# A change to a kernel

A Trainium2 kernel in Tile. Each change is traced through the code before it is run; then its result is given, and at the end why.

## The inputs

From the reference program:

~~~python
D_MODEL = 1024
BATCH = 1
SEQ = 512
DEPTH = 2
N_MIXERS = 2
N_GLA_LAYERS = (DEPTH + 1) // 2
N_SWA_LAYERS = DEPTH // 2
GLA_HEADS = 4
GLA_DK = D_MODEL // 2
GLA_DV = D_MODEL
GLA_HK = GLA_DK // GLA_HEADS
GLA_HV = GLA_DV // GLA_HEADS
GLA_GATE_RANK = 16
GLA_GATE_NORMALIZER = 16.0
GLA_CHUNK = 64
GLA_IN = 2 * GLA_DK + 2 * GLA_DV + GLA_GATE_RANK
SWA_HEAD_DIM = 64
SWA_Q_HEADS = D_MODEL // SWA_HEAD_DIM
SWA_GROUP = 8
SWA_KV_HEADS = SWA_Q_HEADS // SWA_GROUP
SWA_WINDOW = 128
SWA_BLOCK = SWA_WINDOW
SWA_IN = (SWA_Q_HEADS + 2 * SWA_KV_HEADS) * SWA_HEAD_DIM
D_FF = 4 * D_MODEL
NORM_EPS = 1e-6
DEPTH_2 = 1
CONV_CH = D_MODEL
CONV_WIDTH = 31
N_HEADS = 16
HEAD_DIM = 64
ATTN_DIM = N_HEADS * HEAD_DIM
DILATION_GROUPS = ((128, 1), (512, 4), (2048, 16))
ATTN_BLOCK = 128
D_FF_2 = 2816
FFN_CONV_WIDTH = 3
EPS = 1e-6
SPLITS = (2 * CONV_CH, 2 * CONV_CH + ATTN_DIM, 2 * CONV_CH + 2 * ATTN_DIM, 2 * CONV_CH + 3 * ATTN_DIM)
_drawn_inputs = setup_inputs
def setup_inputs(seed=0):
    out = dict(first_inputs(seed))
    for name, value in second_inputs(seed + 1).items():
        if name != "x":
            out[name + "_2"] = value
    return out
def setup_inputs(seed=0):
    import zlib
    import numpy as np
    out = dict(_drawn_inputs(seed))
    spreads = {}
    factors = {'gla_b_gate_up': 8.0,
     'swa_sinks': 7.848,
     'gate_b_2': 8.0,
     'conv_b_2': 8.0,
     'conv_norm_g_2': 3.541,
     'q_norm_g_2': 8.0,
     'k_norm_g_2': 8.0,
     'ffn_conv_b_2': 7.807}
    for name, (base, spread) in spreads.items():
        noise = np.random.default_rng([zlib.crc32(name.encode()), seed]).standard_normal(out[name].shape)
        drawn = base * np.exp(spread * noise) if base else spread * noise
        out[name] = __import__('jax').numpy.asarray(drawn.astype(out[name].dtype))
    for name, factor in factors.items():
        out[name] = (out[name] * factor).astype(out[name].dtype)
    return out
~~~

## The kernel

This version passes the check below. Parts that the changes do not touch are left out, as marked.

~~~python
# ... lines 1 to 5 stand in the diff
from concourse._compat import with_exitstack
F32 = mybir.dt.float32
F32R = mybir.dt.float32r
AF = mybir.ActivationFunctionType
ALU = mybir.AluOpType
AX = mybir.AxisListType
PSUM = bass.MemoryType.PSUM
P = 128
D = 1024
T = 512
NB = T // P
# ... lines 17 to 19 left out
FULL = (0, T)
HALVES = ((0, T // 2), (T // 2, T))
C_ID, C_UL, C_M, C_SWA, C_SEL, C_DIL, C_LNC = 0, 128, 384, 512, 768, 1024, 1536
# ... lines 23 to 28 left out
    same = (i // 64) == (j // 64)
# ... lines 30 to 45 left out
        self.chunks, self.run, self.ticks = chunks, run, ticks
class Task:
    def __init__(self, gen, rate):
        self.gen, self.rate, self.credit = gen, rate, 0.0
        self.done = False
    def step(self):
        try:
            next(self.gen)
        except StopIteration:
            self.done = True
    def drain(self):
# ... lines 57 to 63 stand in the diff
        def pool(name, bufs, **kw):
            return ctx.enter_context(tc.tile_pool(name=name, bufs=bufs, **kw))
        self.const = pool("const", 1)
        self.sml = pool("sml", 2)
        self.stage = pool("stage", self.N_ST)
        self.work = pool("work", self.N_T)
        self.halo = pool("halo", self.N_H)
# ... lines 71 to 73 left out
        self.items = []
        self.tasks = []
        self.pieces = deque()
        self.stages = deque()
        self.quota = 0.0
# ... lines 79 to 84 stand in the diff
    def t(self, pool, shape, tag, dt=F32, bufs=None):
        kw = {} if bufs is None else {"bufs": bufs}
        return pool.tile(shape, dt, tag=tag, name=self.name(tag), **kw)
    def w(self, dt=F32):
        return self.work.tile([P, T], dt, tag="w", name=self.name("w"))
    def small(self, n, tag):
        return self.t(self.sml, [P, n], tag)
    def pair(self):
        return (self.w(F32R), self.w(F32R))
    def acc(self):
        return self.t(self.mm, [P, T], "acc")
    def ps(self):
        return self.t(self.aux, [P, T], "aux")
# ... lines 98 to 103 stand in the diff
        for i, (w, k0, nk, c0) in enumerate(specs):
            at = 0
            while at < nk:
                kt = min(KU, nk - at)
                it.chunks.append((w, k0 + at * P, c0, kt, at, i))
                at += kt
        self.items.append(it)
        return it
    def plan(self):
        for it in self.items:
# ... lines 114 to 120 left out
    def stage_in(self):
        if not self.stages:
            return
        st = self.stages.popleft()
        w, k0, c0, kt, at, i = st["ch"]
# ... lines 126 to 128 left out
    def piece(self):
        it, st, a, b = self.pieces.popleft()
        w, k0, c0, kt, at, i = st["ch"]
        hi, lo = self.pair()
        n = (b - a) * 256
# ... lines 134 to 140 stand in the diff
        it.left -= 1
        if b == kt:
            self.stage_in()
    def pump(self, w=1.0):
        self.quota += w * self.per_tick
        while self.quota >= 1 and self.pieces and self.pieces[0][0] is self.next:
            self.quota -= 1
            self.piece()
    def task(self, gen, rate=1.0):
        t = Task(gen, rate)
        self.tasks.append(t)
        return t
    def tick(self, w=1.0):
        for t in list(self.tasks):
            t.credit += w * t.rate
            while t.credit >= 1 and not t.done:
                t.credit -= 1
                t.step()
        self.tasks = [t for t in self.tasks if not t.done]
    def go(self):
        for i, it in enumerate(self.items):
# ... lines 162 to 168 left out
    def mmF(self, ps, w, i, s, xs, seg, ks=range(8), first=True, last=True):
        a, b = seg
        todo = []
        c = slice(s * P, s * P + P)
        for k in ks:
# ... lines 174 to 180 stand in the diff
        for k in ks:
# ... lines 182 to 188 stand in the diff
        f = (seg[1] - seg[0]) / T * len(ks) / 8
        self.pump(f)
        evac(n, ps, seg)
        self.tick(f)
    def tileT(self, w, i, xs, b, evac, ks=range(8)):
        ps = self.acc()[:, :256]
        self.mmT(ps, w, i, xs, b, ks)
        f = 0.5 * len(ks) / 8
        self.pump(f)
        evac(b, ps)
        self.tick(f)
    def itemsF(self, w, c0, nt, xs, evac, k0=0, nk=8):
        for n in range(0, nt, 2):
            def run(wt, n=n):
# ... lines 203 to 239 stand in the diff
        self.nc.vector.tensor_scalar(out=v[:, :n], in0=src, scalar1=scale, scalar2=EPS, op0=ALU.mult, op1=ALU.add)
# ... lines 241 to 254 stand in the diff
    nc = B.nc
    const = B.const
    cst = const.tile([P, C_DIL], F32, tag="cst", name="cst")
    nc.sync.dma_start(out=cst[:, :P], in_=I["consts"][:, 0:P])
    B.ident = ident = cst[:, C_ID:C_ID + P]
    B.ones = const.tile([P, 1], F32, tag="ones", name="ones")
    nc.vector.memset(B.ones, 1.0)
    B.mhalf = const.tile([P, 32], F32, tag="mhalf", name="mhalf")
    nc.gpsimd.memset(B.mhalf, -0.5)
    xT = const.tile([P, 8, T], F32, tag="xT", name="xT")
    cols = {}
    def vec_group(items, tag, eng):
        st = B.w()
        at = 0
        for key, ap in items:
# ... lines 270 to 273 left out
        ps = B.ps()
# ... lines 275 to 277 left out
        for key, ap in items:
# ... lines 279 to 287 left out
    def params2():
# ... lines 289 to 292 left out
        fw = I["ffn_conv_w_2"][0].rearrange("k (t p) -> (k t) p", p=P)
        vec_group([("fwA", fw[0:88])], "vec5", nc.sync)
        vec_group([("fwB", fw[88:132])], "vec6", nc.sync)
    gcol = lambda name, l: cols[name][:, 8 * l:8 * l + 8]
# ... lines 297 to 330 stand in the diff
        ex, qk, vs, sgs = {}, {}, {}, {}
        def start_block(b):
            blk = slice(b * P, (b + 1) * P)
            ss = B.small(2, "xss")
            for hf in range(2):
                x = S["x"][b][hf]
                pt = B.ps()
                for j in range(4):
                    nc.tensor.transpose(pt[:, j * P:(j + 1) * P], x[:, j * P:(j + 1) * P], ident)
                nc.vector.tensor_copy(xT[:, hf * 4:hf * 4 + 4, blk], pt.rearrange("p (j q) -> p j q", j=4))
                for j in range(hf * 4, hf * 4 + 4):
                    hi, lo = xs[j]
                    split_scaled(hi[:, blk], lo[:, blk], xT[:, j, blk], gcol("mix_pre", 0)[:, j:j + 1])
            for hf in range(2):
                q = B.w()
                nc.scalar.activation(out=q, in_=S["x"][b][hf], func=AF.Square, accum_out=ss[:, hf:hf + 1])
            nc.vector.tensor_tensor(out=ss[:, 0:1], in0=ss[:, 0:1], in1=ss[:, 1:2], op=ALU.add)
            B.rsqrt(st["r"][:, b:b + 1], ss[:, 0:1], 1.0 / D, 1)
        def ev_v(h):
            def f(b, ps):
                if b == 0:
                    vs[h] = [B.w(), B.w()]
                nc.scalar.activation(out=vs[h][b // 2][:, (b % 2) * 256:(b % 2) * 256 + 256], in_=ps, func=AF.Copy, scale=st["r"][:, b:b + 1])
            return f
        def ev_g(h):
            def f(b, ps):
                if b == 0:
                    sgs[h] = [B.w(), B.w()]
                sg = sgs[h][b // 2][:, (b % 2) * 256:(b % 2) * 256 + 256]
                if b == 0 and h == 0:
                    pass
                th = B.w()
                nc.scalar.activation(out=th[:, :256], in_=ps, func=AF.Tanh, scale=S["rh"][:, b:b + 1])
                nc.vector.scalar_tensor_tensor(out=th[:, :256], in0=th[:, :256], scalar=1.0, in1=ps, op0=ALU.add, op1=ALU.mult)
                nc.gpsimd.tensor_tensor(out=sg, in0=th[:, :256], in1=S["gnb"], op=ALU.mult)
# ... lines 366 to 376 stand in the diff
            setup2()
            B.tileT(wt, 1, xs, NB - 1, ev_g(0))
            st["R"] = B.w()
            B.bc_sbuf(st["R"], st["r"], FULL)
            lw = {}
            hi, lo = S["lw"]
# ... lines 383 to 425 left out
                nc.gpsimd.tensor_tensor(out=x, in0=x, in1=st["R"], op=ALU.mult)
# ... lines 427 to 443 left out
        def core(h):
# ... lines 445 to 507 left out
            for e in range(2):
# ... lines 509 to 511 left out
                hl = B.pair()
                B.split(hl[0], hl[1], pt)
                o.append(hl)
        def setup():
# ... lines 516 to 532 left out
        def setup2():
# ... lines 534 to 536 left out
            hi, lo = [B.w(F32R), B.w(F32R)], [B.w(F32R), B.w(F32R)]
# ... lines 538 to 558 left out
        kk = ev_k(0)
# ... lines 560 to 568 left out
            k2(n, ps, seg)
            if n == 0:
                launch(2)
# ... lines 572 to 606 stand in the diff
            nb = (seg[1] - seg[0]) // P
            c = B.small(2, "c")
# ... lines 609 to 616 stand in the diff
        us = [[] for _ in range(NCH)]
        def ev_up(ch):
            def f(n, ps, seg):
# ... lines 620 to 622 left out
                hi, lo = us[ch][n]
# ... lines 624 to 634 left out
        def ev_down(n, ps, seg):
            yw = S["yw"][n]
# ... lines 637 to 641 left out
        def down(ch):
            for c in range(0, 8, 4):
                def run(wt, c=c):
                    for n in range(4):
                        B.tileF(wt, n // 2, n % 2, us[ch], c + n, ev_first if ch == 0 else ev_down, ks=range(4))
                B.add([(w_down, ch * 512, 4, c * P), (w_down, ch * 512, 4, c * P + 256)], run, 2)
        def ev_last(n, ps, seg):
# ... lines 649 to 657 stand in the diff
            r2, r4, c = B.small(2, "r2"), B.small(2, "r4"), B.small(2, "c")
            r = st["r"][:, a // P:b // P]
            nc.vector.tensor_tensor(out=r2, in0=r, in1=r, op=ALU.mult)
            nc.vector.tensor_tensor(out=r4, in0=r2, in1=r2, op=ALU.mult)
# ... lines 662 to 670 left out
        uu = []
        r0 = (NCH - 2) * 512
        def run(wt):
            uu.extend(us[NCH - 2] + us[NCH - 1])
            for n in range(4):
# ... lines 676 to 683 stand in the diff
            self.queue, self.mid, self.stop = deque(), [], False
        def gen(self):
            while True:
                for m in self.mid:
                    m[0] += 1
                if self.mid and self.mid[0][0] >= self.l1 + self.l2:
                    self.stages[2](*self.mid.pop(0)[1:])
                for m in self.mid:
                    if m[0] == self.l1:
                        m[2] = self.stages[1](*m[1:])
                if self.queue:
                    q = self.queue.popleft()
                    self.mid.append([0, q, self.stages[0](q)])
                elif not self.mid and self.stop:
                    return
                yield
    def swa(st, o, w, sinks):
        xs = st["xs"]
        S = {}
        po = {}
        def t0(a):
# ... lines 705 to 732 stand in the diff
            for e in range(2):
                for kk in range(2):
# ... lines 735 to 741 stand in the diff
                nc.scalar.activation(out=v2(pt), in_=v2(pq), func=AF.Copy)
            else:
                nc.scalar.activation(out=pt, in_=pq, func=AF.Copy)
            return pt
        def t2(a, pt):
# ... lines 747 to 758 left out
            if b == NB - 1:
                hl = B.pair()
                B.split(hl[0], hl[1], po[j])
                o.append(hl)
        pipe = Pipe((t0, t1, t2), 4, 3)
        def setup():
            S["bq8"] = B.t(B.sml, [P, 8], "bq8", bufs=1)
# ... lines 766 to 779 stand in the diff
            S["v"] = B.w()
# ... lines 781 to 812 stand in the diff
        S = {}
        cv, o, tha, mb, ms, cs = {}, [], {}, {}, [], []
        po = {}
        def setup():
# ... lines 817 to 830 left out
        def t0(a):
            hp, b, q, k, v = a
            n = (b + 1) * P
            if b == 0:
                S["bias"] = []
                for e in range(2):
                    slope = 2.0 ** (-8.0 * (2 * hp + e + 1) / 16)
                    t = B.w()
                    nc.scalar.activation(out=t, in_=S["dil"], func=AF.Copy, scale=-slope)
# ... lines 840 to 849 stand in the diff
                    out=s[e][:, :n], in0=pp[e][:, :n], in1=S["bias"][e][:, T - n:], scale=1.0, scalar=-3.0e38, op0=ALU.add, op1=ALU.max, accum_out=mx[:, e:e + 1])
            nc.vector.tensor_scalar(out=mx, in0=mx, scalar1=-1.0, scalar2=None, op0=ALU.mult)
            for e in range(2):
# ... lines 853 to 859 stand in the diff
            n = (b + 1) * P
            pt = []
            for e in range(2):
                pq = B.ps()
# ... lines 864 to 869 left out
        def t2(a, pt):
# ... lines 871 to 877 left out
            if b == NB - 1:
                hl = B.pair()
                B.split(hl[0], hl[1], po[hp])
                o.append(hl)
        pipe = Pipe((t0, t1, t2), 2, 1)
        def ev_qkv(g, i):
            def f(b, ps):
                if (g, i) not in S:
                    S[g, i] = [B.w(), B.w()]
                dst = S[g, i][b // 2][:, (b % 2) * 256:(b % 2) * 256 + 256]
                nc.scalar.activation(out=dst, in_=ps, func=AF.Copy, scale=st["r"][:, b:b + 1])
                if i:
                    if (g, "ss") not in S:
                        S[g, "ss"] = B.small(32, "qss")
                    q = B.w()
                    nc.scalar.activation(out=q[:, :256], in_=dst, func=AF.Square)
                    c = (i - 1) * 16 + b * 4
                    nc.vector.tensor_reduce(out=S[g, "ss"][:, c:c + 4], in_=q[:, :256].rearrange("p (h d) -> p h d", d=64), axis=AX.X, op=ALU.add)
                if i == 2 and b == NB - 1:
                    B.task(prep(g), 1.0)
            return f
        def prep(g):
# ... lines 900 to 902 left out
            tr = {}
            for i in (1, 2):
                for hf in range(2):
                    t = S[g, i][hf].rearrange("p (c d) -> p c d", d=64)
                    c = (i - 1) * 16 + hf * 8
                    nc.vector.tensor_tensor(out=t, in0=t, in1=rs[:, c:c + 8].unsqueeze(2).to_broadcast([P, 8, 64]), op=ALU.mult)
            yield
            for s in range(2):
                for i in (1, 2):
                    pq = B.ps()
# ... lines 913 to 921 stand in the diff
                S["task"] = B.task(pipe.gen(), 1.0)
        def ev_gate(n, ps, seg):
            th = S["th", n] = B.w()
            nc.vector.tensor_tensor(out=th, in0=ps, in1=st["R"], op=ALU.mult)
            nc.scalar.activation(out=th, in_=th, func=AF.Tanh, scale=0.5)
        def ev_val(n, ps, seg):
            th = S["th", n]
            a = B.t(B.halo, [P, T + 32], "halo")
            nc.vector.memset(a[:, 0:30], 0.0)
            nc.vector.tensor_tensor(out=a[:, 30:30 + T], in0=ps, in1=st["R"], op=ALU.mult)
            nc.vector.scalar_tensor_tensor(out=a[:, 30:30 + T], in0=th, scalar=1.0, in1=a[:, 30:30 + T], op0=ALU.add, op1=ALU.mult)
# ... lines 933 to 944 stand in the diff
                j, a = S["convs"].popleft()
                c = cv[j] = B.w()
                nc.scalar.activation(out=c, in_=a[:, 30:30 + T], func=AF.Identity, scale=cwt[:, 30, j:j + 1], bias=cols["conv_b_2"][:, j:j + 1])
                for k in range(30):
# ... lines 949 to 955 stand in the diff
            r = B.t(B.sml, [P, NB], "cr", bufs=1)
            B.rsqrt(r, B.tok_sum(S["cacc"], FULL), 1.0 / D, NB)
            yield
            Rc = B.w()
            B.bc_sbuf(Rc, r, FULL)
            yield
            for j in range(8):
# ... lines 963 to 966 left out
                hl = B.pair()
# ... lines 968 to 973 left out
            nc.vector.tensor_tensor(out=t, in0=ps, in1=st["R"], op=ALU.mult)
# ... lines 975 to 977 left out
            nc.vector.tensor_tensor(out=t, in0=ps, in1=st["R"], op=ALU.mult)
# ... lines 979 to 981 left out
        def ev_ya(n, ps, seg):
            t = tha[n]
            nc.vector.scalar_tensor_tensor(out=t, in0=t, scalar=1.0, in1=ps, op0=ALU.add, op1=ALU.mult)
            nc.vector.scalar_tensor_tensor(out=t, in0=t, scalar=0.5, in1=mb[n], op0=ALU.mult, op1=ALU.add)
            hl = B.pair()
            B.split(hl[0], hl[1], t)
            ms.append(hl)
# ... lines 989 to 1000 stand in the diff
            B.rsqrt(nst["r"], B.tok_sum(nst["acc"], FULL), 1.0 / D, NB)
            yield
            nst["R"] = B.w()
            B.bc_sbuf(nst["R"], nst["r"], FULL)
        QKV = (4096, 2048, 3072)
# ... lines 1006 to 1013 stand in the diff
            if g:
                for i in range(3):
                    B.itemT(w, QKV[i] + 256 * g, xs, ev_qkv(g, i))
# ... lines 1017 to 1020 left out
        for n in range(0, 8, 2):
            def run(wt, n=n):
                for s in range(2):
                    B.tileF(wt, 0, s, xs, n + s, ev_gb)
                if n == 0:
                    pipe.stop = True
                    S["task"].drain()
                for s in range(2):
                    B.tileF(wt, 1, s, o, n + s, ev_yb)
                if n == 4:
                    S["conv"].drain()
# ... lines 1032 to 1034 left out
        def run_c(wt):
            S["cn"].drain()
# ... lines 1037 to 1042 left out
    def ffn2(st):
        xs = st["xs"]
        wu, wd = I["w_up_2"][0], I["w_down_2"][0]
        S = {}
# ... lines 1047 to 1061 left out
            nc.vector.tensor_tensor(out=y[:, 2:2 + T], in0=ps, in1=st["R"], op=ALU.mult)
# ... lines 1063 to 1072 left out
        def ev_val(n, ps, seg):
# ... lines 1074 to 1079 left out
            hl = B.pair()
# ... lines 1081 to 1086 left out
        def down(i0, n, last):
            for cp in range(2):
                def run(wt, cp=cp):
                    u = [us[i] for i in range(i0, i0 + n)]
                    for c in range(2):
                        def ev(b, ps, c=c):
                            o = xo[b][cp][:, c * 256:(c + 1) * 256]
                            nc.vector.tensor_tensor(out=o, in0=o, in1=ps, op=ALU.add)
                            if last:
                                cc = cp * 512 + c * 256
                                nc.sync.dma_start(out=out[0, b * P:(b + 1) * P, cc:cc + 256], in_=o)
# ... lines 1098 to 1100 left out
        chunks = [(0, 4), (4, 4), (8, 4), (12, 4), (16, 4), (20, 2)]
        for c, (i0, n) in enumerate(chunks):
            up(i0, n)
            if c:
                down(*chunks[c - 1], False)
# ... lines 1106 to 1117 stand in the diff
    it = {}
    first = B.items[0].run
    def run_first(wt):
        first(wt)
        params1()
        params2()
        s_setup()
        b_setup()
    B.items[0].run = run_first
    k = next(i for i, x in enumerate(B.items) if x.chunks and x.chunks[0][0] is None) if False else None
    B.items[0].own = True
    B.items[0].lo = B.items[1].lo = [nc.gpsimd]
    B.plan()
    g_setup()
    setup1_at = b_setup1
    S1 = [x for x in B.items if x.chunks[0][2] == 4096 and x.chunks[0][0].tensor is I["w_in_2"].tensor][0]
    r0 = S1.run
# ... lines 1135 to 1165 left out
~~~

## The check

Each version is built for the chip and then run in the instruction-level simulator with its race detector on. The run must end, and the outputs must be finite and agree with the reference within bounds. A version can fail by a data race, a semaphore race, a deadlock, NaN or inf, wrong values, a read of memory that it has not written, or a refusal by the build. The simulator fills memory that was never written with NaN and refuses most reads of bytes that still belong to an earlier tile. Tile gives a tile its slot at its first write; tiles of one tag take their slots in the order in which the code first writes them, while other ready work may be reordered; a deadlock over slots is found when the kernel is built.

## Change 1, to the kernel above

~~~diff
--- before.py
+++ after.py
@@ -1,5 +1,5 @@
 from collections import deque
-from contextlib import ExitStack
+from contextlib import ExitStack, nullcontext
 import concourse.bass as bass
 import concourse.tile as tile
 from concourse import mybir
@@ -57,7 +57,10 @@
         while not self.done:
             self.step()
 class Body:
-    N_T, N_ST, N_H = 73, 4, 4
+    URGENT = 300
+    EARLY = 200
+    PW = ((2, 0), (0, 2))
+    N_T, N_ST, N_H = 72, 4, 5
     def __init__(self, ctx, tc):
         self.tc, self.nc = tc, tc.nc
         self.n = 0
@@ -79,6 +82,9 @@
         self.per_tick = 0.0
         self.lo_pat = [self.nc.vector]
         self.lo_i = 0
+        self.strict = False
+        self.steps = []
+        self.waiting = deque()
     def name(self, s):
         self.n += 1
         return f"{s}_{self.n}"
@@ -98,6 +104,21 @@
     def split(self, hi, lo, src, eng=None):
         self.nc.scalar.activation(out=hi, in_=src, func=AF.Copy)
         (eng or self.nc.vector).tensor_tensor(out=lo, in0=src, in1=hi.bitcast(F32), op=ALU.subtract)
+    def stack(self, h, l):
+        t = self.w(F32R)
+        self.move((t[64:, :], h[64:, :]), (t[:64, :], l[64:, :]), (h[64:, :], l[:64, :]))
+        return h, t
+    def twice(self, h):
+        t = self.w(F32R)
+        self.move((t[:64, :], h[64:, :]), (t[64:, :], h[64:, :]), (h[64:, :], h[:64, :]))
+        return h, t
+    def move(self, *pairs):
+        for o, i in pairs:
+            self.nc.sync.dma_start(out=o.bitcast(F32), in_=i.bitcast(F32))
+    def scores(self, ps, q, e, blk, kh, kl, k0, n):
+        c, r = slice(blk * P, blk * P + P), slice(64 * e, 64 * e + 64)
+        self.nc.tensor.matmul(ps, lhsT=q[e][:, c], rhs=kh[e][:, k0:k0 + n], start=True, stop=False)
+        self.nc.tensor.matmul(ps, lhsT=q[e][r, c], rhs=kl[r, k0:k0 + n], start=False, stop=True)
     def add(self, specs, run, ticks):
         it = Item([], run, ticks)
         it.w, it.own = {}, False
@@ -134,7 +155,8 @@
         eng = self.lo_pat[self.lo_i % len(self.lo_pat)]
         self.lo_i += 1
         src = st["t"][:, a:b, :].rearrange("p t n -> p (t n)")
-        self.split(hi[:, :n], lo[:, :n], src, eng)
+        with self.tc.high_priority(self.EARLY):
+            self.split(hi[:, :n], lo[:, :n], src, eng)
         for k in range(a, b):
             s = slice((k - a) * 256, (k - a + 1) * 256)
             it.w[at + k, i] = (hi[:, s], lo[:, s])
@@ -174,7 +196,30 @@
             (wh, wl), (xh, xl) = w[k, i], xs[k]
             todo += [(wh[:, c], xh[:, a:b]), (wl[:, c], xh[:, a:b]), (wh[:, c], xl[:, a:b])]
         for n, (l, r) in enumerate(todo):
-            self.nc.tensor.matmul(ps, lhsT=l, rhs=r, start=first and n == 0, stop=last and n == len(todo) - 1)
+            i = self.nc.tensor.matmul(ps, lhsT=l, rhs=r, start=first and n == 0, stop=last and n == len(todo) - 1)
+            if n == 0:
+                self.lead(i)
+            if n == len(todo) // 2 - 1:
+                self.step()
+        self.step()
+    def mmPair(self, h, w, i, xs, seg, ks):
+        a, b = seg
+        todo = []
+        c = [slice(s * P, s * P + P) for s in range(2)]
+        for k in ks:
+            (wh, wl), (xh, xl) = w[k, i], xs[k]
+            for s in range(2):
+                todo += [(s, wh[:, c[s]], xh[:, a:b]), (s, wl[:, c[s]], xh[:, a:b])]
+        for k in ks:
+            (wh, wl), (xh, xl) = w[k, i], xs[k]
+            for s in range(2):
+                todo += [(s, wh[:, c[s]], xl[:, a:b])]
+        for n, (s, l, r) in enumerate(todo):
+            i = self.nc.tensor.matmul(h[s], lhsT=l, rhs=r, start=n == 2 * s, stop=n >= len(todo) - 2)
+            if n == 0:
+                self.lead(i)
+            if n % 12 == 11:
+                self.step()
     def mmT(self, ps, w, i, xs, blk, ks=range(8)):
         todo = []
         s = slice(blk * P, blk * P + P)
@@ -182,7 +227,34 @@
             (wh, wl), (xh, xl) = w[k, i], xs[k]
             todo += [(xh[:, s], wh), (xh[:, s], wl), (xl[:, s], wh)]
         for n, (l, r) in enumerate(todo):
-            self.nc.tensor.matmul(ps, lhsT=l, rhs=r, start=n == 0, stop=n == len(todo) - 1)
+            i = self.nc.tensor.matmul(ps, lhsT=l, rhs=r, start=n == 0, stop=n == len(todo) - 1)
+            if n == 0:
+                self.lead(i)
+            if n == len(todo) // 2 - 1:
+                self.step()
+        self.step()
+    def lead(self, i):
+        if self.strict:
+            self.tc.keep_in_program_order(i)
+    def urgent(self):
+        return self.tc.high_priority(self.URGENT) if self.strict else nullcontext()
+    def when(self, st, seg, f):
+        self.waiting.append((lambda: st is None or seg in st["ready"], f))
+        self.check()
+    def check(self):
+        while self.waiting and self.waiting[0][0]():
+            with self.urgent():
+                self.waiting.popleft()[1]()
+    def flush(self):
+        while self.waiting:
+            self.step()
+    def step(self):
+        for t in list(self.steps):
+            t.step()
+        self.steps = [t for t in self.steps if not t.done]
+        self.check()
+    def soon(self, gen):
+        self.steps.append(Task(gen, 1.0))
     def tileF(self, w, i, s, xs, n, evac, seg=FULL, ks=range(8)):
         ps = self.acc()[:, :seg[1] - seg[0]]
         self.mmF(ps, w, i, s, xs, seg, ks)
@@ -203,37 +275,56 @@
                 for s in range(2):
                     self.tileF(wt, 0, s, xs, n + s, evac, ks=range(nk))
             self.add([(w, k0, nk, c0 + n * P)], run, 2 * nk / 8)
-    def itemHalves(self, specs, xs, evac, after=None, nk=8):
+    def itemHalves(self, specs, xs, evac, after=None, nk=8, opens=False, st=None):
         def run(wt):
             for seg in HALVES:
                 for i in range(len(specs)):
-                    for s in range(2):
-                        self.tileF(wt, i, s, xs, 2 * i + s, evac, seg, range(nk))
+                    if i == 0 and not opens:
+                        h = [self.acc()[:, :256] for _ in range(2)]
+                        self.mmPair(h, wt, i, xs, seg, range(nk))
+                    else:
+                        ps = self.acc()
+                        h = [ps[:, s * 256:s * 256 + 256] for s in range(2)]
+                        for s in range(2):
+                            self.mmF(h[s], wt, i, s, xs, seg, range(nk))
+                    self.pump(nk / 8 * self.PW[not opens][seg != HALVES[0]])
+                    def ev(i=i, h=h, seg=seg):
+                        for s in range(2):
+                            evac(2 * i + s, h[s], seg)
+                    self.when(st, seg, ev)
+                    self.tick(nk / 8)
                 if after is not None:
-                    after(seg)
+                    self.when(st, seg, lambda seg=seg: after(seg))
+                self.strict = True
+            self.flush()
+            self.strict = opens
         self.add(specs, run, 2 * len(specs) * nk / 8)
     def itemT(self, w, c0, xs, evac):
         def run(wt):
             for b in range(NB):
                 self.tileT(wt, 0, xs, b, evac)
         self.add([(w, 0, 8, c0)], run, 2)
-    def sq_add(self, acc, j, src, seg, bias=None):
+    def sq_add(self, acc, key, src, seg, bias=None, eng=None):
         nc = self.nc
         a, b = seg
         kw = {} if bias is None else {"bias": bias}
-        if j == 0 or j == 7:
-            nc.scalar.activation(out=acc[j // 7][:, a:b], in_=src, func=AF.Square, **kw)
+        if key not in acc:
+            acc[key] = [self.w(), set()]
+        t, begun = acc[key]
+        if seg not in begun and FULL not in begun:
+            begun.add(seg)
+            nc.scalar.activation(out=t[:, a:b], in_=src, func=AF.Square, **kw)
         else:
-            s = self.w()
+            s = self.t(self.halo, [P, T + 32], "halo")
             nc.scalar.activation(out=s[:, :b - a], in_=src, func=AF.Square, **kw)
-            nc.gpsimd.tensor_tensor(out=acc[0][:, a:b], in0=acc[0][:, a:b], in1=s[:, :b - a], op=ALU.add)
+            (eng or nc.gpsimd).tensor_tensor(out=t[:, a:b], in0=t[:, a:b], in1=s[:, :b - a], op=ALU.add)
     def tok_sum(self, acc, seg):
         a, b = seg
         ps = self.ps()
         nb = (b - a) // P
         for i in range(nb):
-            for n, t in enumerate(acc):
-                self.nc.tensor.matmul(ps[:, i:i + 1], lhsT=t[:, a + i * P:a + (i + 1) * P], rhs=self.ones, start=n == 0, stop=n == len(acc) - 1)
+            for n, (t, _) in enumerate(acc.values()):
+                self.lead(self.nc.tensor.matmul(ps[:, i:i + 1], lhsT=t[:, a + i * P:a + (i + 1) * P], rhs=self.ones, start=n == 0, stop=n == len(acc) - 1))
         return ps[:, :nb]
     def rsqrt(self, out, src, scale, n):
         v = self.small(32, "rsv")
@@ -241,14 +332,14 @@
         self.nc.gpsimd.tensor_tensor(out=out, in0=v[:, :n], in1=self.mhalf[:, :n], op=ALU.pow)
     def bcast(self, ps, r, nb):
         for i in range(nb):
-            self.nc.tensor.matmul(ps[:, i * P:(i + 1) * P], lhsT=r[:, i:i + 1].to_broadcast([P, P]), rhs=self.ident, start=True, stop=True)
+            self.lead(self.nc.tensor.matmul(ps[:, i * P:(i + 1) * P], lhsT=r[:, i:i + 1].to_broadcast([P, P]), rhs=self.ident, start=True, stop=True))
     def bc_sbuf(self, R, r, seg):
         a, b = seg
         ps = self.ps()
         self.bcast(ps, r[:, a // P:b // P], (b - a) // P)
         self.nc.scalar.activation(out=R[:, a:b], in_=ps[:, :b - a], func=AF.Copy)
     def state(self):
-        return {"xs": [], "c": {}}
+        return {"xs": [], "ready": set()}
 @with_exitstack
 def body(ctx: ExitStack, tc: tile.TileContext, I: dict, out: bass.AP):
     B = Body(ctx, tc)
@@ -297,34 +388,46 @@
     def split_scaled(hi, lo, src, g):
         nc.scalar.activation(out=hi, in_=src, func=AF.Copy, scale=g)
         nc.vector.scalar_tensor_tensor(out=lo, in0=src, scalar=g, in1=hi.bitcast(F32), op0=ALU.mult, op1=ALU.subtract)
+    SL = {HALVES[0]: (0, 1, 9, 2), HALVES[1]: (1, 2, 4, 2)}
     def closing(st, yw, acc, coef, post_g, next_g, seg, want_R):
         a, b = seg
         nb = (b - a) // P
+        for _ in range(SL[seg][0]):
+            yield
         c = coef(B.tok_sum(acc, seg), seg)
-        yield
+        for _ in range(SL[seg][1]):
+            yield
         pc = B.ps()
         B.bcast(pc, c, nb)
         if not st["xs"]:
             st["xs"] += [B.pair() for _ in range(8)]
-            st["acc"] = (B.w(), B.w())
+            st["acc"] = {}
             st["r"] = B.small(NB, "r")
         for j in range(8):
-            d = B.w()
+            d = B.t(B.halo, [P, T + 32], "halo")
             nc.vector.scalar_tensor_tensor(out=d[:, :b - a], in0=yw[j][:, a:b], scalar=post_g()[:, j:j + 1], in1=pc[:, :b - a], op0=ALU.mult, op1=ALU.mult)
             (nc.vector if j % 2 else nc.gpsimd).tensor_tensor(out=xT[:, j, a:b], in0=xT[:, j, a:b], in1=d[:, :b - a], op=ALU.add)
+            nc.scalar.activation(out=st["xs"][j][0][:, a:b], in_=xT[:, j, a:b], func=AF.Copy, scale=next_g()[:, j:j + 1])
         for j in range(8):
             hi, lo = st["xs"][j]
-            split_scaled(hi[:, a:b], lo[:, a:b], xT[:, j, a:b], next_g()[:, j:j + 1])
-        for j in range(8):
-            B.sq_add(st["acc"], j, xT[:, j, a:b], seg)
-        for _ in range(1 if want_R else 8):
-            yield
-        B.rsqrt(st["r"][:, a // P:b // P], B.tok_sum(st["acc"], seg), 1.0 / D, nb)
-        if want_R:
-            yield
-            if "R" not in st:
-                st["R"] = B.w()
-            B.bc_sbuf(st["R"], st["r"], seg)
+            nc.vector.scalar_tensor_tensor(out=lo[:, a:b], in0=xT[:, j, a:b], scalar=next_g()[:, j:j + 1], in1=hi.bitcast(F32)[:, a:b], op0=ALU.mult, op1=ALU.subtract)
+        def norm():
+            for _ in range(SL[seg][2] if want_R else 16):
+                yield
+            for j in range(8):
+                B.sq_add(st["acc"], j % 2 if want_R else 0, xT[:, j, a:b], seg, None, nc.vector if want_R and j % 2 else None)
+            for _ in range(1):
+                yield
+            ts = B.tok_sum(st["acc"], seg)
+            B.rsqrt(st["r"][:, a // P:b // P], ts, 1.0 / D, nb)
+            for _ in range(SL[seg][3]):
+                yield
+            if want_R:
+                if "R" not in st:
+                    st["R"] = B.w()
+                B.bc_sbuf(st["R"], st["r"], seg)
+            st["ready"].add(seg)
+        yield from norm()
     def gla(st, o, w, w_gu, b_gu, g_norm):
         xs = st["xs"]
         S = {}
@@ -366,11 +469,11 @@
             return f
         def run0(wt):
             for b in range(NB):
-                start_block(b)
-                nc.vector.tensor_scalar(out=S["rh"][:, b:b + 1], in0=st["r"][:, b:b + 1], scalar1=0.5, scalar2=None, op0=ALU.mult)
                 if b < 2:
                     for _ in range(4):
                         B.piece()
+                start_block(b)
+                nc.vector.tensor_scalar(out=S["rh"][:, b:b + 1], in0=st["r"][:, b:b + 1], scalar1=0.5, scalar2=None, op0=ALU.mult)
                 B.tileT(wt, 0, xs, b, ev_v(0))
                 if b:
                     B.tileT(wt, 1, xs, b - 1, ev_g(0))
@@ -572,35 +675,30 @@
         B.itemsF(w, 768, 2, xs, k23)
         B.itemT(w, 1024 + 768, xs, ev_v(3))
         B.itemT(w, 2048 + 768, xs, with_launch(ev_g(3), 3, 3))
-        return setup, setup2, lambda: [S[h].drain() for h in range(3)], lambda: S[3].drain()
-    def out_proj(w, o, most, rest, n_most, bias, post_g, next_g, st, want_R):
+        return setup, setup2, lambda n: [S[h].drain() for h in range(n // 2)]
+    def out_proj(w, o, need, cuts, bias, post_g, next_g, st, want_R):
         S = {}
         def evac(n, ps, seg):
             a, b = seg
             bb = None if bias is None else bias()[:, n:n + 1]
             if n == 0:
                 S["yw"] = [B.w() for _ in range(8)]
-                S["acc"] = (B.w(), B.w())
+                S["acc"] = {}
             if bias is None:
                 nc.scalar.activation(out=S["yw"][n][:, a:b], in_=ps, func=AF.Copy)
             else:
                 nc.scalar.activation(out=S["yw"][n][:, a:b], in_=ps, func=AF.Identity, bias=bb)
-            B.sq_add(S["acc"], n, ps, seg, bb)
+            B.sq_add(S["acc"], int(n == 7), ps, seg, bb, nc.vector if n == 6 else None)
         def run(wt):
-            most()
-            pss = []
-            for n in range(3):
-                ps = B.acc()
-                B.mmF(ps, wt, n // 2, n % 2, o, FULL, range(n_most), last=False)
-                B.pump(n_most / 8)
-                B.tick(n_most / 8)
-                pss.append(ps)
-            rest()
-            for n in range(3):
-                B.mmF(pss[n], wt, n // 2, n % 2, o, FULL, range(n_most, 8), first=False)
-                B.pump(1 - n_most / 8)
-                evac(n, pss[n], FULL)
-                B.tick(1 - n_most / 8)
+            pss = [B.acc() for _ in range(3)]
+            for a, b in zip((0,) + cuts, cuts + (8,)):
+                need(b)
+                for n in range(3):
+                    B.mmF(pss[n], wt, n // 2, n % 2, o, FULL, range(a, b), first=a == 0, last=b == 8)
+                    B.pump((b - a) / 8)
+                    if b == 8:
+                        evac(n, pss[n], FULL)
+                    B.tick((b - a) / 8)
             B.tileF(wt, 1, 1, o, 3, evac)
         B.add([(w, 0, 8, 0), (w, 0, 8, 256)], run, 4)
         def coef(ps, seg):
@@ -609,8 +707,8 @@
             B.rsqrt(c[:, :nb], ps, 1.0 / D, nb)
             return c
         def after(seg):
-            S["t"] = B.task(closing(st, S["yw"], S["acc"], coef, post_g, next_g, seg, want_R), 2.0)
-        B.itemHalves([(w, 0, 8, 512), (w, 0, 8, 768)], o, lambda n, ps, seg: evac(n + 4, ps, seg), after)
+            B.soon(closing(st, S["yw"], S["acc"], coef, post_g, next_g, seg, want_R))
+        B.itemHalves([(w, 0, 8, 512), (w, 0, 8, 768)], o, lambda n, ps, seg: evac(n + 4, ps, seg), after, opens=True)
     def mlp(st, w_up, w_down, post_g, next_g, nst, want_R):
         S = {}
         NCH = 8
@@ -649,9 +747,9 @@
             a, b = seg
             yw = S["yw"][n][:, a:b]
             if n == 0:
-                S["acc"] = (B.w(), B.w())
+                S["acc"] = {}
             nc.vector.tensor_tensor(out=yw, in0=yw, in1=ps, op=ALU.add)
-            B.sq_add(S["acc"], n, yw, seg)
+            B.sq_add(S["acc"], int(n == 7), yw, seg, None, nc.vector if n == 6 else None)
         def coef(ps, seg):
             a, b = seg
             nb = (b - a) // P
@@ -676,8 +774,8 @@
                 B.tileF(wt, n // 2, n % 2, uu, n, ev_last)
         B.add([(w_down, r0, 8, 0), (w_down, r0, 8, 256)], run, 4)
         def after(seg):
-            B.task(closing(nst, S["yw"], S["acc"], coef, post_g, next_g, seg, want_R), 2.0)
-        B.itemHalves([(w_down, r0, 8, 512), (w_down, r0, 8, 768)], uu, lambda n, ps, seg: ev_last(n + 4, ps, seg), after)
+            B.soon(closing(nst, S["yw"], S["acc"], coef, post_g, next_g, seg, want_R))
+        B.itemHalves([(w_down, r0, 8, 512), (w_down, r0, 8, 768)], uu, lambda n, ps, seg: ev_last(n + 4, ps, seg), after, opens=True)
     class Pipe:
         def __init__(self, stages, l1, l2):
             self.stages, self.l1, self.l2 = stages, l1, l2
@@ -705,28 +803,26 @@
             j, b, q = a
             g = j // 4
             lo = 0 if b else 128
-            s = B.w()
-            mx, sm, es = B.t(B.sml, [P, 2], "amx", bufs=4), B.t(B.sml, [P, 2], "asm", bufs=4), B.t(B.sml, [P, 2], "aes", bufs=4)
-            pp = [B.ps(), B.ps()]
+            s = [B.w(), B.w()]
+            mx, sm = B.t(B.sml, [P, 2], "amx", bufs=4), B.t(B.sml, [P, 2], "asm", bufs=4)
+            pp = B.ps()
             for e in range(2):
-                rows = slice(64 * e, 64 * e + 64)
-                nc.tensor.matmul(pp[e][:, lo:256], lhsT=q[rows, b * P:(b + 1) * P], rhs=S["kd"][g][rows, (b - 1) * P + lo:(b + 1) * P], start=True, stop=True)
+                nc.gpsimd.tensor_copy(s[e][:, 256:257], S["nsk"][:, 2 * j + e:2 * j + e + 1])
+                B.scores(pp[:, e * 256:e * 256 + 256], q, e, b, S["kd"][g], S["kl"][g], max(b - 1, 0) * P, 256)
             for e in range(2):
                 nc.vector.tensor_tensor_reduce(
-                    out=s[:, e * 256 + lo:e * 256 + 256], in0=pp[e][:, lo:256], in1=cst[:, C_SWA + lo:C_SWA + 256],
-                    scale=1.0, scalar=S["snk"][:, 2 * j + e:2 * j + e + 1], op0=ALU.add, op1=ALU.max, accum_out=mx[:, e:e + 1])
-            nc.vector.tensor_tensor(out=es, in0=S["snk"][:, 2 * j:2 * j + 2], in1=mx, op=ALU.subtract)
-            nc.vector.tensor_scalar(out=mx, in0=mx, scalar1=-1.0, scalar2=None, op0=ALU.mult)
+                    out=s[e][:, lo:256], in0=pp[:, e * 256:e * 256 + 256 - lo], in1=cst[:, C_SWA + lo:C_SWA + 256],
+                    scale=-1.0, scalar=S["nsk"][:, 2 * j + e:2 * j + e + 1], op0=ALU.add, op1=ALU.min, accum_out=mx[:, e:e + 1])
             for e in range(2):
-                c = slice(e * 256 + lo, e * 256 + 256)
-                nc.scalar.activation(out=s[:, c], in_=s[:, c], func=AF.Exp, bias=mx[:, e:e + 1], accum_out=sm[:, e:e + 1])
-            nc.scalar.activation(out=es, in_=es, func=AF.Exp)
-            nc.vector.tensor_tensor(out=sm, in0=sm, in1=es, op=ALU.add)
+                nc.scalar.activation(out=s[e][:, lo:257], in_=s[e][:, lo:257], func=AF.Exp, scale=-1.0, bias=mx[:, e:e + 1], accum_out=sm[:, e:e + 1])
             nc.vector.reciprocal(out=sm, in_=sm)
             for e in range(2):
-                c = slice(e * 256 + lo, e * 256 + 256)
-                nc.vector.tensor_scalar(out=s[:, c], in0=s[:, c], scalar1=sm[:, e:e + 1], scalar2=None, op0=ALU.mult)
+                if NRM[e]:
+                    nc.scalar.activation(out=s[e][:, lo:256], in_=s[e][:, lo:256], func=AF.Copy, scale=sm[:, e:e + 1])
+                else:
+                    nc.vector.tensor_scalar(out=s[e][:, lo:256], in0=s[e][:, lo:256], scalar1=sm[:, e:e + 1], scalar2=None, op0=ALU.mult)
             return s
+        NRM = (0, 0)
         def t1(a, s):
             j, b, q = a
             pq = B.ps()
@@ -735,7 +831,7 @@
                     if b == 0 and kk == 0:
                         continue
                     c = slice(e * 256 + kk * P, e * 256 + kk * P + P)
-                    nc.tensor.transpose(pq[:, c], s[:, c], ident)
+                    nc.tensor.transpose(pq[:, c], s[e][:, kk * P:kk * P + P], ident)
             pt = B.w()
             if b == 0:
                 v2 = lambda t: t.rearrange("p (e k q) -> p e k q", e=2, k=2)[:, :, 1, :]
@@ -766,14 +862,17 @@
             nc.vector.tensor_scalar(out=S["bq8"], in0=cols["swa_b_in"][:, 0:8], scalar1=0.125, scalar2=None, op0=ALU.mult)
             S["snk"] = B.t(B.sml, [P, 16], "snk", bufs=1)
             nc.sync.dma_start(out=S["snk"], in_=sinks.partition_broadcast(P))
+            S["nsk"] = B.t(B.sml, [P, 16], "nsk", bufs=1)
+            nc.vector.tensor_scalar(out=S["nsk"], in0=S["snk"], scalar1=-1.0, scalar2=None, op0=ALU.mult)
         def ready():
-            S["kd"] = []
+            S["kd"], S["kl"] = [], []
             for g in range(2):
                 ps = B.ps()
                 nc.tensor.matmul(ps, lhsT=cst[:, C_SEL + g * P:C_SEL + (g + 1) * P], rhs=S["kT"], start=True, stop=True)
-                t = B.w()
-                nc.scalar.activation(out=t, in_=ps, func=AF.Copy)
-                S["kd"].append(t)
+                kh, kl = B.pair()
+                B.split(kh, kl, ps)
+                S["kd"].append((kh, kh))
+                S["kl"].append(kl)
             pv = B.ps()
             for b in range(NB):
                 nc.tensor.transpose(pv[:, b * P:(b + 1) * P], S["vT"][:, b * P:(b + 1) * P], ident)
@@ -781,32 +880,36 @@
             nc.vector.tensor_copy(S["v"], pv)
             for j in range(2):
                 pipe.queue.extend((j, b, S["q", j]) for b in range(NB))
-            S["task"] = B.task(pipe.gen(), 4.0)
+            S["task"] = B.task(pipe.gen(), 3.0)
         def ev(n, ps, seg):
             a, b = seg
             key = ["kT", "vT", ("q", 0), ("q", 1)][n] if n < 4 else ("q", n - 2)
             if key not in S:
-                S[key] = B.w()
-            t = S[key][:, a:b]
-            nc.vector.tensor_tensor(out=t, in0=ps, in1=st["R"][:, a:b], op=ALU.mult)
+                S[key] = B.w() if n < 2 else B.pair()
+            t = S[key][:, a:b] if n < 2 else B.w()[:, :b - a]
             if n < 2:
+                nc.vector.tensor_tensor(out=t, in0=ps, in1=st["R"][:, a:b], op=ALU.mult)
                 nc.scalar.activation(out=t, in_=t, func=AF.Identity, bias=cols["swa_b_in"][:, 8 + n:9 + n])
             else:
-                nc.scalar.activation(out=t, in_=t, func=AF.Identity, scale=0.125, bias=S["bq8"][:, n - 2:n - 1])
+                bq = S["bq8"][:, n - 2:n - 1]
+                h, l = S[key][0][:, a:b], S[key][1][:, a:b]
+                nc.vector.scalar_tensor_tensor(out=t, in0=ps, scalar=0.125, in1=st["R"][:, a:b], op0=ALU.mult, op1=ALU.mult)
+                nc.scalar.activation(out=h, in_=t, func=AF.Identity, bias=bq)
+                nc.vector.scalar_tensor_tensor(out=l, in0=t, scalar=bq, in1=h.bitcast(F32), op0=ALU.add, op1=ALU.subtract)
+                if b == T:
+                    S[key] = B.stack(*S[key])
             if n >= 4:
                 pipe.queue.extend((n - 2, b_, S[key]) for b_ in range(NB))
         def after(seg):
             if seg[1] == T:
                 ready()
-        B.itemHalves([(w, 0, 8, 1024), (w, 0, 8, 0)], xs, ev, after)
+        B.itemHalves([(w, 0, 8, 1024), (w, 0, 8, 0)], xs, ev, after, st=st)
         B.itemsF(w, 256, 6, xs, lambda n, ps, seg: ev(n + 4, ps, seg))
-        def most():
-            while len(o) < 6:
+        def need(n):
+            pipe.stop = n == 8
+            while len(o) < n:
                 S["task"].step()
-        def rest():
-            pipe.stop = True
-            S["task"].drain()
-        return setup, most, rest
+        return setup, need
     def block2(st, nst):
         xs = st["xs"]
         w = I["w_in_2"][0]
@@ -840,10 +943,14 @@
                     nc.gpsimd.tensor_tensor(out=t, in0=t, in1=S["lnc"], op=ALU.add)
                     S["bias"].append(t)
             mx, sm = B.t(B.sml, [P, 2], "amx", bufs=4), B.t(B.sml, [P, 2], "asm", bufs=4)
-            pp = [B.ps(), B.ps()]
+            m = max(n, 256)
+            if b < 2:
+                pp = B.ps()
+                pp = [pp[:, :256], pp[:, 256:]]
+            else:
+                pp = [B.ps(), B.ps()]
             for e in range(2):
-                rows = slice(64 * e, 64 * e + 64)
-                nc.tensor.matmul(pp[e][:, :n], lhsT=q[rows, b * P:(b + 1) * P], rhs=k[rows, :n], start=True, stop=True)
+                B.scores(pp[e][:, :m], q, e, b, k[:2], k[2], 0, m)
             s = [B.w(), B.w()]
             for e in range(2):
                 nc.vector.tensor_tensor_reduce(
@@ -853,7 +960,7 @@
                 nc.scalar.activation(out=s[e][:, :n], in_=s[e][:, :n], func=AF.Exp, bias=mx[:, e:e + 1], accum_out=sm[:, e:e + 1])
             nc.vector.reciprocal(out=sm, in_=sm)
             for e in range(2):
-                nc.vector.tensor_scalar(out=s[e][:, :n], in0=s[e][:, :n], scalar1=sm[:, e:e + 1], scalar2=None, op0=ALU.mult)
+                nc.scalar.activation(out=s[e][:, :n], in_=s[e][:, :n], func=AF.Copy, scale=sm[:, e:e + 1])
             return s
         def t1(a, s):
             b = a[1]
@@ -913,9 +1020,9 @@
                     for b in range(NB):
                         c = (b % 2) * 256 + s * P
                         nc.tensor.transpose(pq[:, b * P:(b + 1) * P], S[g, i][b // 2][:, c:c + P], ident)
-                    t = B.w()
-                    nc.scalar.activation(out=t, in_=pq, func=AF.Copy, scale=S["qkg"][:, i - 1:i])
-                    tr[i] = t
+                    hl = B.pair()
+                    split_scaled(hl[0], hl[1], pq, S["qkg"][:, i - 1:i])
+                    tr[i] = B.stack(*hl) if i == 1 else B.twice(hl[0]) + (hl[1],)
                 pipe.queue.extend((2 * g + s, b, tr[1], tr[2], S[g, 0]) for b in range(NB))
                 yield
             if g == 0:
@@ -933,12 +1040,12 @@
             S["convs"].append((n, a))
             if n == 0:
                 S["conv"] = B.task(conv(), S_CONV)
-        S_CONV = 1.0
+        S_CONV = 1.1
         S["convs"] = deque()
         S["cdone"] = 0
         def conv():
             cwt = S["cwt"]
-            S["cacc"] = (B.w(), B.w())
+            S["cacc"] = {}
             while S["cdone"] < 8:
                 while not S["convs"]:
                     yield
@@ -949,7 +1056,7 @@
                     nc.vector.scalar_tensor_tensor(out=c, in0=a[:, k:k + T], scalar=cwt[:, k, j:j + 1], in1=c, op0=ALU.mult, op1=ALU.add)
                     if k % 5 == 4:
                         yield
-                B.sq_add(S["cacc"], j, c, FULL)
+                B.sq_add(S["cacc"], 0, c, FULL)
                 S["cdone"] += 1
         def conv_norm():
             r = B.small(NB, "r2")
@@ -989,12 +1096,12 @@
         def ev_out(n, ps, seg):
             if n == 0:
                 nst["xs"] += [B.pair() for _ in range(8)]
-                nst["acc"] = (B.w(), B.w())
+                nst["acc"] = {}
                 nst["r"] = B.small(NB, "r")
             nc.vector.scalar_tensor_tensor(out=xT[:, n, :], in0=ps, scalar=0.5, in1=xT[:, n, :], op0=ALU.mult, op1=ALU.add)
             hi, lo = nst["xs"][n]
             split_scaled(hi, lo, xT[:, n, :], cols["norm2_g_2"][:, n:n + 1])
-            B.sq_add(nst["acc"], n, xT[:, n, :], FULL)
+            B.sq_add(nst["acc"], n // 4, xT[:, n, :], FULL)
             if n == 7:
                 B.task(norm_end(), 2.0)
         def norm_end():
@@ -1006,8 +1113,18 @@
         def run0(wt):
             for b0 in (0, 2):
                 for i in range(2):
+                    ps = B.acc()
                     for b in (b0, b0 + 1):
-                        B.tileT(wt, i, xs, b, ev_qkv(0, i))
+                        B.mmT(ps[:, (b % 2) * 256:(b % 2) * 256 + 256], wt, i, xs, b)
+                        B.pump(0.5)
+                    def ev(i=i, ps=ps, b0=b0):
+                        for b in (b0, b0 + 1):
+                            ev_qkv(0, i)(b, ps[:, (b % 2) * 256:(b % 2) * 256 + 256])
+                    B.when(st, HALVES[b0 // 2], ev)
+                    B.tick(1.0)
+                B.strict = True
+            B.flush()
+            B.strict = False
         B.add([(w, 0, 8, QKV[0]), (w, 0, 8, QKV[1])], run0, 4)
         B.itemT(w, QKV[2], xs, ev_qkv(0, 2))
         for g in range(4):
@@ -1106,12 +1223,12 @@
         down(*chunks[-1], True)
     sts = [B.state() for _ in range(6)]
     o1, o2 = [], []
-    g_setup, g_setup2, most, rest = gla(sts[0], o1, I["gla_w_in"][0], I["gla_w_gate_up"][0], I["gla_b_gate_up"][0], I["gla_g_norm"][0])
+    g_setup, g_setup2, need = gla(sts[0], o1, I["gla_w_in"][0], I["gla_w_gate_up"][0], I["gla_b_gate_up"][0], I["gla_g_norm"][0])
     post = lambda n, l: (lambda: gcol(n, l))
-    out_proj(I["gla_w_out"][0], o1, most, rest, 6, None, post("ln_mix_post", 0), post("ln_mlp_pre", 0), sts[1], False)
+    out_proj(I["gla_w_out"][0], o1, need, (6,), None, post("ln_mix_post", 0), post("ln_mlp_pre", 0), sts[1], False)
     mlp(sts[1], I["mlp_w_up"][0], I["mlp_w_down"][0], post("ln_mlp_post", 0), post("mix_pre", 1), sts[2], True)
-    s_setup, most, rest = swa(sts[2], o2, I["swa_w_in"][0], I["swa_sinks"][0])
-    out_proj(I["swa_w_out"][0], o2, most, rest, 6, lambda: cols["swa_b_out"], post("ln_mix_post", 1), post("ln_mlp_pre", 1), sts[3], False)
+    s_setup, need = swa(sts[2], o2, I["swa_w_in"][0], I["swa_sinks"][0])
+    out_proj(I["swa_w_out"][0], o2, need, (4, 6), lambda: cols["swa_b_out"], post("ln_mix_post", 1), post("ln_mlp_pre", 1), sts[3], False)
     mlp(sts[3], I["mlp_w_up"][1], I["mlp_w_down"][1], post("ln_mlp_post", 1), lambda: cols["norm1_g_2"], sts[4], True)
     b_setup, b_setup1 = block2(sts[4], sts[5])
     ffn2(sts[5])
~~~

### Trace

1. Hunks in order.
- `nullcontext` is imported. The work pool (tag "w") goes 73→72 and the halo pool 4→5. `strict`, `steps` and `waiting` are new.
- `stack`, `twice`, `move`: SBUF-to-SBUF DMAs on `nc.sync` between partition halves of [128,512] F32R tiles, both sides bitcast to F32.
- `scores`: two F32R matmuls, K=128 then K=64, into one PSUM slice.
- `piece`: the split gets a priority.
- `mmF`, `mmT`, new `mmPair`: these call `lead` and `step`. The helpers `when`, `check`, `flush` and `soon` are new.
- `itemHalves`: two 256-column halves in one "acc" tile, or two tiles through `mmPair`. Evacuation is deferred.
- `sq_add`, `tok_sum`: keyed accumulators, scratch from tag "halo".
- `closing`: driven by `step`, `d` from "halo", `st["ready"]`.
- `run0` in gla: pieces before `start_block`.
- `out_proj`, `mlp`: `need`, `cuts`, `soon`, `opens=True`.
- swa: hi/lo q and k, both heads in one "aux" tile, sink in column 256, `nsk`.
- block2: `scores`, ScalarE normalisation, `stack`/`twice`, acc keys, deferred `ev_qkv`.

2. Space. One "w" slot of 2048 B per partition is removed and one "halo" slot of (512+32)·4 = 2176 B is added. `nsk` adds 64 B and tag "aes" goes away. The growth is about 130 B. The other pool sizes are left out, so the total cannot be formed.

3. `stack` arithmetic. h holds head 0 in rows 0–63 and head 1 in rows 64–127. The moves are `t[64:]←h[64:]`, `t[:64]←l[64:]`, `h[64:]←l[:64]`. So q[0] = [hi0; lo0] and q[1] = [lo1; hi1]. The third DMA overwrites what the first reads. This is a write-after-read on tile h, and Tile tracks it. In `scores`, the first matmul contracts all 128 rows with `kh[e]`. In swa `kd` carries the KV head in both halves, as the old `rows` slicing required, so the result is (hi+lo)·kh. The second matmul uses `r = 64e..`, which is hi0 for e=0 and hi1 for e=1, against `kl[r]`. Only lo·lo is dropped. In `twice`, t receives head 1 twice, then `h[64:]←h[:64]`. So `k[:2]` holds each head doubled and `k[2]` is the untouched lo. The algebra agrees.

4. Are the DMA operands legal? The Trainium skill, "DMA: Bandwidth & Descriptors", says a float32r destination always casts, which only GpSimd may issue. `move` bitcasts both sides to F32, so these are plain copies on `nc.sync`. The matmul then reads as F32R bytes that a DMA wrote as F32. Whether the builder demands a rounding producer for an F32R operand, the Trainium skill does not say. This stays open as a possible refusal.

5. PSUM banks in `scores`. swa now has `pp = B.ps()`, a single bank, with head e in columns e·256 to e·256+255. The issue order is:
- A0: K=128, rows 0–127, start.
- B0: K=64, rows 0–63, stop.
- A1: K=128, start.
- B1: K=64, rows 64–127.

The written-bits are sound. A1 clears the bank's bits only after group 0 is complete, and B1 adds onto bits that A1 set. The Trainium skill, "PSUM — Partial Sum Buffer", states that different row tiles may not access one bank at once, and that software must order them. The measured collision is between row tiles of one tiling mode. B0 (tile row 0) and B1 (tile row 64) are such a pair, and they now share a bank. The old code gave them `pp = [B.ps(), B.ps()]`. Tile gives two TensorE instructions queue order only.

What stands between them is A1, which spans all 128 rows. The Trainium skill, "TensorE: Matmul & The Clock Gate", says matmuls start and end in program order and overlap across distinct row groups. A1 shares row groups with both B0 and B1, so it cannot run beside either as a separate row tile. This argues that B0 has drained before B1 begins, but no semaphore states it. All four matmuls write one tile `pp`. A1 needs `q[1]`, which arrives by two DMAs, while B1 depends on A1 through the same columns. So A1 always precedes B1, and B0 precedes B1 in the queue at worst directly: A1 could be scheduled before B0.

6. Can that reordering happen? Order A0, A1, B0, B1 would make B0 and B1 adjacent, and A1's start would clear group 0's bits. Both groups write the same tile and bank. A1 is traced after B0, and same-bank accesses within a tensor keep queue order. The order therefore remains as traced. block2 at b=0,1 has the same pattern with `pp[:, :256], pp[:, 256:]`. At b=2,3, m = 384 and 512, in separate banks. A conflict here is possible, not certain.

7. swa indices. For b=0: lo=128, k0=0, keys 0–255 are computed, and `in0` takes 128 columns (keys 0–127) into `s[e][:, 128:256]`. For b=1: k0=0, keys 0–255. For b=3: k0=256, keys 256–511, in bounds. The reduce gives s = −(score+mask) and a minimum seeded with −sink, so mx = −max. `Exp` with scale −1 and bias mx gives exp(x−max), and column 256 gives exp(sink−max) into the sum. Column 256 is written by the GpSimd copy from `nsk`, which `s_setup` writes in item 0. `t1` skips kk=0 at b=0, so unwritten columns are not read.

8. `mmPair` flags. The first four entries have s = 0,0,1,1. `start=n == 2*s` fires at n=0 and n=2, each in its own "acc" tile. The last two entries are s=0 and s=1, both with stop. In the shared-tile branch the two `mmF` groups run one after the other, so they do not interleave.

9. `sq_add` with `out_proj`. n=0–3 run FULL on key 0. n=4–6 find `FULL in begun` and add. n=7 opens key 1 per half and writes that half first. `tok_sum` reads only `seg`, after `after(seg)`, which queues behind the evacuations. In `closing`, keys j%2 (key 0 alone without `want_R`) are begun per segment. Every read range has a writer.

10. Trace order across items. `closing` for half 0 starts after the first segment. With SL (0,1,·,·) it writes `xs` within two steps of the second segment. Half 1 needs 1+2 yields, so it writes `xs` at the fourth step of the next item. In swa, `mmPair` with 48 matmuls gives four steps and the two `mmF` give four more, before segment 1 is read. In block2 `run0`, four `mmT` give eight steps before b=2. The first mlp item, lines 624–634, is left out.

11. Slots under deferral. In swa, half 0 is ready after 1+9+1+2 further steps, about seven of which remain when the item opens. Half 0 holds three "acc" tiles. The release comes near step 8, around the first allocation of segment 1. Half 1 needs about 11 steps, reached within `mmPair` of segment 1. The "acc" count is left out. `out_proj` shows at least three. `pc` is read before `norm` yields, so "aux" is not held. The peak "w" count cannot be formed.

12. Weighing. No certain fault follows from the printed lines. The possible faults, in order:
- a bank conflict reported between the two K=64 matmuls of `scores` in one bank;
- refusal of F32R bytes written by DMA;
- a slot deadlock under deferral.

The riskiest new access is B1 into `pp[:, 256:512]`. It is separated from B0 by the full-array `matmul(ps, lhsT=q[e][:, c], rhs=kh[e]...)`. A pass is forecast with modest confidence.

Verdict before the run: it passes the check (chance of passing: 57 in 100).

### Result

The version failed with a data race.

~~~text
PsumBankConflict: PSUM bank conflict (core 0): PE WRITE(aux_1283_6268) and the earlier PE WRITE(aux_1283_6268) both use PSUM bank 3, partitions 0-31, and nothing orders them: the earlier instruction is PE instruction #3473 and engine PE is only synchronized with PE instructions through #3441. PSUM collision: two Tensor Engine matmuls from different row tiles (stationary operands at SBUF partitions 0 and 64, tiling mode 64x128) write the same PSUM bank quadrant (partitions 0-127 and 0-127) without ordering. The PE array runs different row tiles of one tiling mode concurrently; on trn2 this is NRT error 1004 (PSUM_COLLISION) at 4 or more fp32 columns per matmul and silently wrong sums at 1-2 columns.
Prior Instruction I-6271 :  PE Matmult wait:S[DVE_49]>=625 out=[dt.float32@aux_1283_6268_set:[[512, 128], [1, 256]]] in=[dt.float32r@w_1263_6203_set:[[512, 64], [1, 256]], dt.float32r@w_1235_6037_set:[[512, 64], [1, 128]]] start_tensor_calc=False stop_tensor_calc=True tile_size=(64, 128) tile_position=(0, 0) 
Current Instruction I-6274 :  PE Matmult out=[dt.float32@aux_1283_6268_set+256:[[512, 128], [1, 256]]] in=[dt.float32r@w_1263_6203_set+32768:[[512, 64], [1, 256]], dt.float32r@w_1258_6188_set+32768:[[512, 64], [1, 128]]] start_tensor_calc=False stop_tensor_calc=True tile_size=(64, 128) tile_position=(64, 0)  update:S[PE_49]+=10
~~~

## Trying a fix

Step 5 found this fault. I-6271 (rows 0-63, columns 0-255) and I-6274 (rows 64-127, from column 256) are its B0 and B1 in aux_1283_6268, bank 3. Each head needs its own bank, in swa and in the `b < 2` branch of block2.

~~~diff
--- before.py
+++ after.py
@@ -806,11 +806,11 @@
             s = [B.w(), B.w()]
             mx, sm = B.t(B.sml, [P, 2], "amx", bufs=4), B.t(B.sml, [P, 2], "asm", bufs=4)
-            pp = B.ps()
+            pp = [B.ps(), B.ps()]
             for e in range(2):
                 nc.gpsimd.tensor_copy(s[e][:, 256:257], S["nsk"][:, 2 * j + e:2 * j + e + 1])
-                B.scores(pp[:, e * 256:e * 256 + 256], q, e, b, S["kd"][g], S["kl"][g], max(b - 1, 0) * P, 256)
+                B.scores(pp[e][:, :256], q, e, b, S["kd"][g], S["kl"][g], max(b - 1, 0) * P, 256)
             for e in range(2):
                 nc.vector.tensor_tensor_reduce(
-                    out=s[e][:, lo:256], in0=pp[:, e * 256:e * 256 + 256 - lo], in1=cst[:, C_SWA + lo:C_SWA + 256],
+                    out=s[e][:, lo:256], in0=pp[e][:, :256 - lo], in1=cst[:, C_SWA + lo:C_SWA + 256],
                     scale=-1.0, scalar=S["nsk"][:, 2 * j + e:2 * j + e + 1], op0=ALU.add, op1=ALU.min, accum_out=mx[:, e:e + 1])
             for e in range(2):
@@ -945,9 +945,5 @@
             mx, sm = B.t(B.sml, [P, 2], "amx", bufs=4), B.t(B.sml, [P, 2], "asm", bufs=4)
             m = max(n, 256)
-            if b < 2:
-                pp = B.ps()
-                pp = [pp[:, :256], pp[:, 256:]]
-            else:
-                pp = [B.ps(), B.ps()]
+            pp = [B.ps(), B.ps()]
             for e in range(2):
                 B.scores(pp[e][:, :m], q, e, b, k[:2], k[2], 0, m)
~~~

Each head's K=64 matmul now writes its own live PSUM tile, and two live tiles never share a bank, so row tiles 0 and 64 no longer meet in one. Columns and `lo` offsets stay equal to the old halves. The cost is one more aux slot per `t0`; the kernel before the change held two there, and block2 still does for b of 2 and 3. The open risks are a slot deadlock or a later fault hidden behind this one. Chance of passing: 82 in 100.

The patched version passed the check.

The run confirms that with two `B.ps()` tiles per `t0` the check passes, without a slot deadlock. It is a cure by separate banks, though not run on a chip. It gives up only the packing of two heads into one bank. The swa and block2 hunks were run together, so neither is proven alone; the printed lines show no other place to mend.

## Why change 1 failed

The rule is the one that step 5 cites from the PSUM page: different row tiles may not access one bank at the same time, and software must synchronise them. Before the change the two heads used the same row slices, and `pp = [B.ps(), B.ps()]` protected them by giving each its own bank. On a chip an overlap gives error 1004; whether the full-array matmul between the pair prevents it is not settled here.

The trace in hindsight. Step 5 found the pair and the rule, then argued them away: "This argues that B0 has drained before B1 begins, but no semaphore states it." It took a full-array matmul in between for synchronisation. Program order of start and end is not a wait. Step 6 settled queue order, which step 5 had itself called all that Tile gives. Step 12's "No certain fault follows from the printed lines" was wrong: they show the shared bank and no wait between the two K=64 writes.

Step 2's growth of "about 130 B" is also wrong: the pools add 128 B and `nsk` 64 B, and the four 8 B slots of "aes" go, which makes 160 B unpadded, or 64 B when each small slot is padded to 32 B.

Step 11 miscounts: half 0 has 13 yields, so 14 steps. Eight pass in the closing item, which leaves six, not "about seven", with release at step 6, not "near step 8". The other suspicions, F32R operands written by DMA and slots under deferral, did not occur: the failing version was built and reached the simulator. The patched version keeps `move` and the deferral, and passes.

To carry over. When a change packs two matmul outputs into one PSUM tile, compare the start partitions of their stationary operands: different row tiles of one tiling mode, here at partitions 0 and 64, that write the same partition quadrants need separate banks or real synchronisation. Queue order, even with a full-array matmul traced in between, was not accepted as ordering here.
